# A change to a kernel

A Trainium2 kernel in Tile. Each change is traced through the code before it is run; then its result is given, and at the end why.

## The inputs

From the reference program:

~~~python
D_MODEL = 2048
BATCH = 1
SEQ = 256
DEPTH = 2
N_A_LAYERS = DEPTH // 2
N_B_LAYERS = DEPTH - N_A_LAYERS
EPS = 1e-6
GLA_HEADS = 4
GLA_KEY_DIM = D_MODEL // 2
GLA_VAL_DIM = D_MODEL
GLA_HEAD_K = GLA_KEY_DIM // GLA_HEADS
GLA_HEAD_V = GLA_VAL_DIM // GLA_HEADS
GLA_GATE_RANK = 16
GLA_GATE_NORMALIZER = 16.0
GLA_CHUNK = 64
MOBA_HEADS = 16
MOBA_HEAD_DIM = D_MODEL // MOBA_HEADS
MOBA_BLOCK = 256
MOBA_TOPK = 3
MOBA_Q_CHUNK = 32
REL_BUCKETS = 32
REL_MAX_DISTANCE = 128
FFN_HIDDEN = ((8 * D_MODEL // 3 + 255) // 256) * 256
CONV_WIDTH = 3
kernel_name = "yoco_gla_moba_convffn_t5bias"
_drawn_inputs = setup_inputs
def setup_inputs(seed: int = 0) -> dict:
    key = jax.random.key(seed)
    ks = jax.random.split(key, 21)
    f32 = jnp.float32
    def nrm(k, shape, scale):
        return jax.random.normal(k, shape, f32) * scale
    def gain(k, shape):
        return 1.0 + 0.02 * jax.random.normal(k, shape, f32)
    D, KD, VD, R = D_MODEL, GLA_KEY_DIM, GLA_VAL_DIM, GLA_GATE_RANK
    HD = MOBA_HEADS * MOBA_HEAD_DIM
    F = FFN_HIDDEN
    return {
        "x": nrm(ks[0], (BATCH, SEQ, D), 1.0),
        "gla_norm": gain(ks[1], (N_A_LAYERS, D)),
        "gla_w_in": nrm(ks[2], (N_A_LAYERS, D, 2 * KD + 2 * VD), D ** -0.5),
        "gla_gk_w1": nrm(ks[3], (N_A_LAYERS, D, R), D ** -0.5),
        "gla_gk_w2": nrm(ks[4], (N_A_LAYERS, R, KD), R ** -0.5),
        "gla_gk_b": nrm(ks[5], (N_A_LAYERS, KD), 0.1),
        "gla_o_norm": gain(ks[6], (N_A_LAYERS, GLA_HEAD_V)),
        "gla_w_out": nrm(ks[7], (N_A_LAYERS, VD, D), VD ** -0.5),
        "kv_norm": gain(ks[8], (D,)),
        "kv_w": nrm(ks[9], (D, 2 * HD), D ** -0.5),
        "k_norm_w": gain(ks[10], (MOBA_HEAD_DIM,)),
        "moba_norm": gain(ks[11], (N_B_LAYERS, D)),
        "moba_w_q": nrm(ks[12], (N_B_LAYERS, D, HD), D ** -0.5),
        "moba_q_norm": gain(ks[13], (N_B_LAYERS, MOBA_HEAD_DIM)),
        "moba_w_out": nrm(ks[14], (N_B_LAYERS, HD, D), HD ** -0.5),
        "rel_bias": nrm(ks[15], (REL_BUCKETS, MOBA_HEADS), 0.2),
        "ffn_norm": gain(ks[16], (DEPTH, D)),
        "ffn_w_up": nrm(ks[17], (DEPTH, D, 2 * F), D ** -0.5),
        "ffn_conv_w": nrm(ks[18], (DEPTH, CONV_WIDTH, 2 * F), CONV_WIDTH ** -0.5),
        "ffn_conv_b": nrm(ks[19], (DEPTH, 2 * F), 0.02),
        "ffn_w_down": nrm(ks[20], (DEPTH, F, D), F ** -0.5),
    }
def setup_inputs(seed=0):
    import zlib
    import numpy as np
    out = dict(_drawn_inputs(seed))
    spreads = {}
    factors = {'gla_o_norm': 4.389,
     'kv_norm': 8.0,
     'k_norm_w': 8.0,
     'moba_norm': 8.0,
     'moba_q_norm': 8.0,
     'ffn_norm': 3.051,
     'ffn_conv_b': 3.02,
     'rel_bias': 3.101}
    for name, (base, spread) in spreads.items():
        noise = np.random.default_rng([zlib.crc32(name.encode()), seed]).standard_normal(out[name].shape)
        drawn = base * np.exp(spread * noise) if base else spread * noise
        out[name] = __import__('jax').numpy.asarray(drawn.astype(out[name].dtype))
    for name, factor in factors.items():
        out[name] = (out[name] * factor).astype(out[name].dtype)
    return out
~~~

## The kernel

This version passes the check below. Parts that the changes do not touch are left out, as marked.

~~~python
import math
from contextlib import ExitStack, nullcontext
import concourse.bass as bass
import concourse.tile as tile
from concourse import mybir
from concourse._compat import with_exitstack
F32 = mybir.dt.float32
F32R = mybir.dt.float32r
I32 = mybir.dt.int32
AF = mybir.ActivationFunctionType
OP = mybir.AluOpType
AX = mybir.AxisListType
PSUM = bass.MemoryType.PSUM
DRAM = bass.MemoryType.DRAM
D = 2048
S = 256
KT = D // 128
NP = KT // 2
KD = 1024
VD = 2048
GH = 4
HV = VD // GH
MH = 16
F = 5632
FT = F // 128
EPS = 1e-6
NEG = -3.0e38
C_GN, C_KVN, C_MN, C_FN, C_ON, C_KN, C_QN, C_CW = 0, 16, 32, 48, 80, 84, 85, 86
C_CB = C_CW + 2 * 3 * 2 * FT
NC_COLS = C_CB + 2 * 2 * FT
def _order(text):
    words = text.replace("|", " ").split()
    return [(int(k.rstrip("+")), k.endswith("+")) for k in words], len(text.split("|")[1].split())
EARLY = (1, 3, 5, 7, 9, 11, 13)
ORDERS = {
# ... lines 36 to 46 left out
DIRECT = ("k", "mq", "g", "up")
BLOCKS = (0, 4, 8, 12, 16)
GROUPS = [j for j in range(FT // 2) if j not in BLOCKS and j - 1 not in BLOCKS]
TURNS = ((0, (1, 2)), (0, (1, 2)), (1, (0, 1)), (1, (0, 1)), (1, (1, 2)), (1, (1, 2)))
class WeightStream:
    AHEAD = 2
    def __init__(self, tc, raw, parts):
        self.tc, self.nc, self.raw, self.parts = tc, tc.nc, raw, parts
        self.chunks, self.halves = [], []
        self.tiles, self.split = {}, {}
        self.n_dma = self.n_split = 0
        self.cuts, self.lead, self.deep, self.free = {}, {}, set(), set()
        self.sums, self.slot, self.first = {}, None, []
        self.latest = []
    def add(self, w, g, cols):
        for c0 in range(0, cols, 2048):
            n = min(2048, cols - c0)
            for o in range(0, n, 1024):
                self.halves.append((len(self.chunks), o, "plain"))
            self.chunks.append((w, g, c0, n))
    def add_quads(self, w, g, order, deep, free):
        first = len(self.halves)
        for i, (_, seven) in enumerate(order[0]):
            c = len(self.chunks)
            self.halves += ([(c, 0, "b11"), (c, 1024, "wide"), (c, 0, "t13"), (c, 0, "t24")] if seven else
                            [(c, 0, "wide"), (c, 1024, "wide")])
            self.chunks.append((w, g, 2048 * i, 2048))
        if deep:
            self.deep.update(range(first, len(self.halves)))
        if free:
            self.free.update(range(first, len(self.halves)))
    def _dma(self, upto):
        while self.n_dma < min(upto, len(self.chunks)):
            w, g, c0, n = self.chunks[self.n_dma]
            t = self.raw.tile([128, 2048], F32, name="wraw")
            for a, b in self.cuts.get(self.n_dma, ((0, n),)):
                rows = w[g, 128 * c0:128 * (c0 + n)].rearrange("(p c) -> p c", p=128)
                self.nc.sync.dma_start(t[:, a:b], rows[:, a:b])
                for job in self.lead.get((self.n_dma, a), ()):
                    job()
            self.tiles[self.n_dma] = t
            self.n_dma += 1
    def _sums(self, c):
        V, src = self.nc.vector, self.tiles[c]
        t13, t24 = (self.slot([128, 1024], F32, k) for k in ("t13", "t24"))
        V.tensor_sub(t13, src[:, 512:1536], src[:, 0:1024])
        V.tensor_add(t24[:, :512], t13[:, 512:], src[:, :512])
        V.tensor_sub(t24[:, 512:], src[:, 1536:], t24[:, :512])
        self.sums[c] = {"t13": t13, "t24": t24}
    def behind(self):
        stack = ExitStack()
        for ins in self.latest:
            stack.enter_context(self.tc.issue_after(ins))
        return stack
    def in_order(self, n, engine):
        return self.tc.issue_after(self.latest[engine]) if n not in self.free and self.latest else nullcontext()
    def prefetch(self, i):
        nc = self.nc
        while self.n_split < len(self.halves):
# ... lines 106 to 109 left out
            self._dma(c + 1)
            for c_, _, kind_ in self.halves[n:n + (5 if n in self.deep else 3)]:
                if kind_ == "b11" and c_ not in self.sums:
                    self._dma(c_ + 1)
                    self._sums(c_)
            src = self.sums[c][kind] if kind in ("t13", "t24") else self.tiles[c][:, o:o + 1024]
            if kind == "b11":
                src = src[:, :512]
            if kind != "plain" and n % 4 == 3 or n in self.deep and n % 2:
                hi, lo = self.slot([128, 1024], F32R, "whi"), self.slot([128, 1024], F32R, "wlo")
            else:
                hi = self.parts.tile([128, 1024], F32R, name="whi")
                lo = self.parts.tile([128, 1024], F32R, name="wlo")
            for a, b in ((0, 512), (512, 1024)) if n < 2 else ((0, src.shape[1]),):
                with self.tc.issue_after(self.first[min(n, 1)]) if n + a else nullcontext():
                    with self.in_order(n, 0):
                        one = nc.scalar.copy(hi[:, a:b], src[:, a:b])
                with self.in_order(n, 1):
                    two = nc.vector.tensor_sub(lo[:, a:b], src[:, a:b], hi[:, a:b].bitcast(F32))
                self.latest = [one.ins, two.ins]
            self.split[n] = (hi, lo)
            self.n_split += 1
            if kind == "t24":
                del self.sums[c]
            if kind == "wide" and o == 1024 or kind == "plain" and (
                    self.n_split == len(self.halves) or self.halves[self.n_split][0] != c):
                del self.tiles[c]
                self._dma(c + 4)
    def get(self, i):
        self.prefetch(i)
        return self.split.pop(i)
@with_exitstack
def trunk(ctx: ExitStack, tc: tile.TileContext, xT, x0g, x_tok, cst, msk, w1p, w2a, w_k, w_qa, w_v2, w_v, w_gs, w_g, w_go,
# ... lines 143 to 145 left out
    V, A, T = nc.vector, nc.scalar, nc.tensor
    keep = ctx.enter_context(tc.tile_pool(name="keep", bufs=1))
    big = ctx.enter_context(tc.tile_pool(name="big", bufs=38))
    raw = ctx.enter_context(tc.tile_pool(name="raw", bufs=3))
    parts = ctx.enter_context(tc.tile_pool(name="parts", bufs=3))
    tmp = ctx.enter_context(tc.tile_pool(name="tmp", bufs=7))
    small = ctx.enter_context(tc.tile_pool(name="small", bufs=2))
    banks = ctx.enter_context(tc.tile_pool(name="banks", bufs=8, space=PSUM))
    dram = ctx.enter_context(tc.tile_pool(name="dram", bufs=1, space=DRAM))
    def slot(shape, dt, name):
        return big.tile(shape, dt, name=name, tag="slot")
    def temp(name, shape=(128, 2, S), dt=F32):
        return tmp.tile(list(shape), dt, name=name, tag="temp")
    def bank(name, shape):
        return banks.tile(list(shape), F32, name=name, tag="bank")
    def accs():
        return [bank(f"acc{t}", (128, 512)) for t in range(2)]
    ws = WeightStream(tc, raw, parts)
    plan = [(w_v2, 1, 16384), (w_v, 2, 8192), (w_k, "k", None), (w_qa, 2, 8192), (w_gs, "g", None), (w_g, 2, 8192), (w_go, "go", None),
            (w_up0s, w_up0, "up"), (w_dn0, "dn0", None),
            (w_mq, (0,), 8192), (w_mqs, "mq", None), (w_mq, (1,), 8192), (w_kk, 4, 8192), (w_kv, 4, 8192), (w_mo, "mo", None),
            (w_up1s, w_up1, "up"), (w_dn1, "dn1", None)]
    for w, groups, cols in plan:
        if cols == "up":
            for J in range(FT // 2):
                if J in BLOCKS:
                    ws.add_quads(w, BLOCKS.index(J), ORDERS["up"][BLOCKS.index(J)], False, False)
                elif J in GROUPS:
                    ws.add(groups, GROUPS.index(J), 8192)
            continue
        if cols is None:
            for g, order in enumerate(ORDERS[groups]):
                ws.add_quads(w, g, order, groups in ("go", "mo"), groups == "mo")
            continue
        for g in range(groups) if isinstance(groups, int) else groups:
            ws.add(w, g, cols)
    ws.slot = slot
    hs = [slot([128, 2, 2, S], F32, f"h{p}") for p in range(NP // 2)]
    h = [hs[p // 2][:, p % 2] for p in range(NP)]
    cs = keep.tile([128, NC_COLS], F32, name="cs")
    mk = keep.tile([128, 256], F32, name="mk")
    ones = keep.tile([128, 128], F32R, name="ones")
    kqw = keep.tile([128, 1], F32, name="kqw")
    mhalf = keep.tile([128, 8], F32, name="mhalf")
# ... lines 190 to 199 left out
    def load_x(p, i=slice(0, 2), queue=nc.sync):
        return queue.dma_start(h[p][:, i], xT[p].rearrange("a (b c) -> a b c", b=2)[:, i])
    begun = A.dma_start(h0[:, 0], x0g)
    with tc.issue_after(begun.ins):
        begun = load_x(0, 1, A)
    with tc.issue_after(begun.ins):
        A.preload_act_table_set("natural_log_exp_and_others")
        load_x(1, queue=A)
    ws.cuts = {0: ((0, 512), (512, 1024), (1024, 2048)), 1: ((0, 1024), (1024, 2048))}
    ws.lead[2, 0] = [lambda: nc.sync.dma_start(cs[:, :C_CW], cst[:, :C_CW])]
    for p, at in ((2, (1, 1024)), (3, (2, 0)), (4, (3, 0)), (5, (4, 0)), (6, (5, 0)), (7, (6, 0))):
        ws.lead.setdefault(at, []).append(lambda p=p: load_x(p))
    w1f = slot([128, KT, 16], F32, "w1f")
    w2s = slot([17, KD], F32, "w2s")
    def load_rest():
        nc.sync.dma_start(w1f.rearrange("a b c -> a (b c)"), w1p)
        nc.sync.dma_start(w2s, w2a)
        nc.sync.dma_start(cs[:, C_CW:], cst[:, C_CW:])
        nc.sync.dma_start(mk, msk)
    def load_rows(c):
        xt.append(slot([128, 2, 512], F32, "xt"))
        nc.sync.dma_start(xt[c], x_tok[:, :, 512 * c:512 * c + 512].rearrange("t p f -> p t f"))
    xt = []
    for c in range(4):
        ws.lead.setdefault((5 + c, 0), []).append(lambda c=c: load_rows(c))
    ws.lead[9, 0] = [load_rest]
    ws._dma(3)
    ident = mk[:, 0:128]
    tri = mk[:, 128:256].bitcast(I32)
    def col(c):
        return gn[:, c - C_GN:c - C_GN + 1] if C_GN <= c < C_GN + KT else cs[:, c:c + 1]
    def make_xw(p, c, name, src):
        x = slot([128, 2, 2 * S], F32R, name)
        for i in range(2):
            n = col(c + 2 * p + i)
            if not ws.first:
                hi = V.tensor_scalar(x[:, i, :S], src[:, i, :], n, None, op0=OP.mult)
            else:
                hi = A.activation(x[:, i, :S], src[:, i, :], AF.Copy, scale=n)
            ws.first.append(hi.ins)
            V.scalar_tensor_tensor(x[:, i, S:], src[:, i, :], n, x[:, i, :S].bitcast(F32),
                                   op0=OP.mult, op1=OP.subtract)
        return x
    def spread_sum(ps, sq):
        halves_ = temp("sum_parts", dt=F32R)
        split(halves_[:, 0], halves_[:, 1], sq)
        for i in range(2):
            T.matmul(ps, ones, halves_[:, i], start=i == 0, stop=i == 1)
    cur = [0]
    later = []
    def after(steps, job):
        later.append((cur[0] + steps, job))
    def step():
        due = [job for at, job in later if at <= cur[0]]
        later[:] = [(at, job) for at, job in later if at > cur[0]]
        for job in due:
            job()
        halves_ = ws.get(cur[0])
        cur[0] += 1
        return halves_
    def gemm_tok(xs, groups=1, evacuate=lambda ps: ps):
        out_ = [accs() for _ in range(groups)]
        for q0 in range(0, KT, 2):
            for ps in out_:
                hi, lo = step()
                for ks in ((0,), (1,)) if cur[0] < 3 and groups > 1 else ((0, 1),):
                    tiles_ = [(q0 + k, t, k * 512) for k in ks for t in range(2)]
                    for x0 in (0, S):
                        for kt, t, c in tiles_:
                            T.matmul(ps[t], xs(kt)[:, x0 + 128 * t:x0 + 128 * t + 128], hi[:, c:c + 512],
                                     start=kt == 0 and x0 == 0, stop=False)
                    for kt, t, c in tiles_:
                        T.matmul(ps[t], xs(kt)[:, 128 * t:128 * t + 128], lo[:, c:c + 512],
                                 start=False, stop=kt == KT - 1)
        got = out_ if groups > 1 else evacuate(out_[0])
        ws.prefetch(cur[0])
        return got
    def behind(job):
        with ws.behind():
            job()
    def combine(k, halves_, into, wait=0):
        (a0, a1), (b0, b1) = halves_
        t = temp("comb", (128, 4, 128))
        V.tensor_add(t[:, 0], a1, b1)
        V.tensor_sub(t[:, 1], t[:, 0], a0)
        V.tensor_sub(t[:, 2], a0, a1)
        V.tensor_sub(t[:, 3], b0, t[:, 1])
        def rounded():
            c = slot([128, 4, 2, 128], F32R, "comb")
            split(c[:, :, 0], c[:, :, 1], t)
            into[k] = c
        if wait:
            after(wait, lambda: behind(rounded))
        else:
            rounded()
    def combine_parts(k, xs, into, wait=0):
        t = temp("whole")
        V.tensor_add(t, xs[k][:, :, :S], xs[k][:, :, S:])
        combine(k, [(t[:, i, :128], t[:, i, 128:]) for i in range(2)], into, wait)
    def combine_late(k, xs, into):
        behind(lambda: combine_parts(k, xs, into, 2))
    def sevens(name):
        return {k for order, _ in ORDERS[name] for k, seven in order if seven}
    def down(name, xs, combos, res, done, jobs, only=None):
        for b, (order, n_tail) in enumerate(ORDERS[name]):
            if only not in (None, b):
                continue
            loaded = (name, b) != ("dn1", 1)
            new = [k for k, seven in order if seven and k not in combos]
            todo = {i: list(js) for i, js in jobs.get(b, {}).items()}
            for k in new:
                at = next(i for i, (k_, _) in enumerate(order) if k_ == k)
                back, make = {"dn": (4, combine_late), "up": (2, combine_late)}.get(name[:2], (2, combine_parts))
                todo.setdefault(max(at - back, 0), []).append(lambda k=k, make=make: make(k, xs, combos))
            p = {}
            left = dict.fromkeys(range(1, 9), 0)
            for k, seven in order:
                for n in ((1, 5, 7, 6, 4, 3, 2) if seven else (2, 3, 4, 8, 2, 3, 4, 8)):
                    left[n] += 3
            begun = set()
            def prods(*todo, apart=()):
                w = step()
                for n, _, _ in todo:
                    if n not in p:
                        p[n] = bank(f"p{n}", (128, 512))
                turns = [(xi, wi, job) for xi, wi in ((0, 0), (1, 0), (0, 1)) for job in todo]
                if apart:
                    turns.sort(key=lambda turn: apart.index(turn[2][0]))
                for xi, wi, (n, x, f) in turns:
                    left[n] -= 1
                    T.matmul(p[n], x[xi], w[wi][:, 512 * f:512 * f + 512], start=n not in begun, stop=left[n] == 0)
                    begun.add(n)
            def part(k, i, t):
                x = xs[k][:, i, 128 * t:]
                return x[:, :128], x[:, S:S + 128]
            def comb(k, f):
                return combos[k][:, f, 0], combos[k][:, f, 1]
            last = max(i for i, (k, seven) in enumerate(order) if seven)
            for i, (k, seven) in enumerate(order[:-n_tail]):
                for job in todo.get(i, ()):
                    job()
                if seven:
# ... lines 342 to 344 left out
                    prods((6, comb(k, 1), 0), (4, part(k, 1, 1), 1))
                else:
                    for a in range(2):
                        prods(*((n, part(k, a, t), f)
                                for n, t, f in ((2, 0, a), (3, 0, 1 - a), (4, 1, a), (8, 1, 1 - a))))
                if i == last and name not in DIRECT:
                    kept = [slot([128, 2, 512], F32, "kept") for _ in range(2)] if loaded else []
                    for f, x in enumerate(kept):
                        for t in range(2):
                            nc.gpsimd.dma_start(x[:, t], res(t, 2 * b + f))
                    r = [temp(f"c{n}", (128, 512)) for n in range(4)]
                    A.copy(r[0], p[1])
                    V.tensor_add(r[1], r[0], p[6])
# ... lines 358 to 363 left out
            for f, ns in enumerate(((2, 4), (3, 8))):
                for i, (k, _) in enumerate(order[-n_tail:]):
# ... lines 366 to 368 left out
                    prods(*((n, part(k, a, t), a) for a in range(2) for t, n in enumerate(ns)),
                          apart=ns if final else ())
                    if i == 0 and name not in DIRECT and loaded:
                        with ws.behind():
                            for t in range(2):
                                V.tensor_add(r[2 * t + f], r[2 * t + f], kept[f][:, t])
                if f:
                    ws.prefetch(cur[0])
                if name in DIRECT:
                    if f == 0:
                        r = [temp(f"c{n}", (128, 512)) for n in range(4)]
                        A.copy(r[0], p[1])
                        V.tensor_add(r[1], r[0], p[6])
# ... lines 382 to 396 left out
    def rows(xs):
        return lambda kt: xs[kt // 2][:, kt % 2, :]
    def split(dst_hi, dst_lo, src):
        A.copy(dst_hi, src)
        V.tensor_sub(dst_lo, src, dst_hi.bitcast(F32))
    class Norm:
        def __init__(self, c, name, woven=False):
            self.c, self.name, self.is_woven, self.xs = c, name, woven, []
            self.ss = small.tile([128, 2, 4], F32, name="ss_n")
        def operand(self, p, src):
            self.xs.append(make_xw(p, self.c, self.name, src))
        def square(self, t, c, src):
            A.activation(temp("junk", (128, 512)), src, AF.Square, accum_out=self.ss[:, t, c:c + 1])
        def close(self):
            m = small.tile([128, 2], F32, name="m_n")
            self.col = small.tile([128, 2], F32, name="col_n")
            V.tensor_reduce(m, self.ss, axis=AX.X, op=OP.add)
            V.tensor_scalar(m, m, 1.0 / D, EPS, op0=OP.mult, op1=OP.add)
            nc.gpsimd.tensor_tensor(self.col, m, mhalf[:, :2], op=OP.pow)
        def weave(self):
            self.woven = small.tile([128, 2], F32, name="woven_n")
            for t in range(2):
                for i in range(4):
                    q = 2 * (i % 2) + t
                    A.copy(self.woven[32 * i:32 * i + 32, t:t + 1], self.col[32 * q:32 * q + 32, i // 2:i // 2 + 1])
        def spread(self, to):
            d = temp("diag", (128, 2, 128))
            for t in range(2):
                V.tensor_scalar(d[:, t], ident, self.col[:, t:t + 1], None, op0=OP.mult)
            ps = bank("row", (128, S))
            spread_sum(ps, d.rearrange("p a b -> p (a b)"))
            A.copy(to, ps[:to.shape[0]])
# ... lines 429 to 442 left out
    vg = [[slot([128, 2, 512], F32R, f"vg{hd}") for t in range(2)] for hd in range(GH)]
    def split_rows(v, src, scale):
        A.activation(v[:, 0, :], src, AF.Copy, scale=scale)
        V.scalar_tensor_tensor(v[:, 1, :], src, scale, v[:, 0, :].bitcast(F32), op0=OP.mult, op1=OP.subtract)
    def v_out(v, ps, n):
        r0, r1 = (n.col[:, t:t + 1] for t in range(2))
        split_rows(v[0], ps[0], r0)
        A.activation(v[1], ps[1], AF.Copy, scale=r1)
    def mix(out_, v, n, ph, pl, p1):
        vh, vl = v[0][:, 0, n:n + 128], v[0][:, 1, n:n + 128]
        T.matmul(out_, vh, ph, start=True, stop=False)
        T.matmul(out_, vh, pl, start=False, stop=False)
        T.matmul(out_, vl, ph, start=False, stop=False)
        T.matmul(out_[:, 128:], v[1][:, n:n + 128], p1, start=False, stop=True)
    def turned(name, groups, a=4, t=2):
        scratch_ = dram.tile([groups, 4, 32, 4, a * t * 32], F32, name=name)
        def fresh():
            return slot([128, 4, a, t, 32], F32, "z")
        def square(z, src, t):
            V.transpose(z[:, :, :, t].rearrange("p q a c -> p a q c"), src.rearrange("p (a q c) -> p a q c", q=4, c=32))
        def store(g, z):
            nc.gpsimd.dma_start(scratch_[g].rearrange("i r q x -> (i r) (q x)"),
                                z.rearrange("p q a t c -> p (q a t c)"))
        def load(g):
            f = slot([128, 4, a * t * 32], F32, "turned")
            for q in range(4):
                nc.gpsimd.dma_start(f[32 * q:32 * q + 32], scratch_[g][:, :, q].rearrange("i r x -> r i x"))
            return f.rearrange("p i (a t c) -> p a t i c", a=a, t=t)
        def through(g, z, jobs, fetch=2):
            got = {}
            after(1, lambda: store(g, z))
            after(fetch, lambda: got.update(f=load(g)))
            def run(job):
                with ws.behind():
                    job(got["f"])
            for lag, job in jobs:
                after(lag, lambda job=job: run(job))
        return fresh, square, through
    w1s = [slot([128, 8, 128], F32R, f"w1s{i}") for i in range(2)]
# ... lines 482 to 492 left out
    def gate_rank():
        zps = bank("z", (128, 512))
        for kt in range(KT):
            T.matmul(zps, w1s[kt // 8][:, kt % 8, :], xs(kt), start=kt == 0, stop=kt == KT - 1)
        zt, zl = temp("zt", (16, S)), temp("zl", (16, S))
        A.copy(zt, zps[:16, S:])
        A.copy(zl, zps[32:48, :S])
# ... lines 500 to 505 left out
    def gate_logits(hd):
        gp = bank("gk", (128, 2, S))
        for i in range(2):
            T.matmul(gp[:, i, :], w2t[:, (2 * hd + i) * 128:(2 * hd + i + 1) * 128], zst,
                     start=True, stop=True)
        gp = gp.rearrange("p a b -> p (a b)")
        A.activation(la[hd // 2][:, hd % 2], gp, AF.Abs)
        A.activation(ng[hd // 2][:, hd % 2], gp, AF.Relu, scale=-1.0 / 16.0)
    def gate_decay():
        for i in range(2):
            A.activation(la[i], la[i], AF.Exp, scale=-1.0)
        for i in range(2):
            A.activation(la[i], la[i], AF.Ln, bias=1.0)
            V.scalar_tensor_tensor(la[i], la[i], -1.0 / 16.0, ng[i], op0=OP.mult, op1=OP.subtract)
        for hd in range(GH):
            V.tensor_tensor_scan(bt[hd // 2][:, hd % 2], smask, la[hd // 2][:, hd % 2], 0.0, OP.mult, OP.add)
    def gate_split():
        for i in range(2):
            split(w1s[i][:, :, :16], w1s[i][:, :, 32:48], w1f[:, 8 * i:8 * i + 8, :])
        A.copy(w2t[0:17], w2s)
        A.copy(w2t[64:81], w2s)
        V.tensor_sub(w2t[32:49], w2s, w2t[0:17].bitcast(F32))
    def v_gla(hd, ps):
        for t in range(2):
            split_rows(vg[hd][t], ps[t], nrm.col[:, t:t + 1])
    after(18, gate_split)
    after(21, gate_rank)
# ... lines 533 to 539 left out
        after(0, lambda hd=hd, ps=ps: v_gla(hd, ps))
    def chunks(t):
        return t.rearrange("p a (c j) -> p a c j", j=64)
    def tiles(t):
        return t.rearrange("p a (c j) -> p a c j", j=128)
    kie, qq, dec = [], [], []
    def blocks(t):
        return t.rearrange("p (t i c) -> p t i c", t=2, i=4)
    def ordered(name, f, scale):
        w = temp(name)
        for i in range(2):
            A.activation(blocks(w[:, i]), f[:, i], AF.Copy, scale=scale[i] if isinstance(scale, list) else scale)
        return w
    def chunks(t):
        return t.rearrange("p a (c j) -> p a c j", j=64)
    def tiles(t):
        return t.rearrange("p a (c j) -> p a c j", j=128)
    kie, qq, dec = [], [], []
    def keys(hd, f):
        k = ordered("k", f, 1.0)
        b = bcum[hd]
        d = small.tile([128, 2, 4], F32, name="dec", bufs=4)
        last = chunks(b)[:, :, :, 63:64]
        A.activation(d[:, :, :, None], last, AF.Exp)
        ke = slot([128, 2, 2, 2, 128], F32, "kie")
        qk = slot([128, 2, 2 * S], F32, "qq")
        eb = temp("eb")
        A.activation(eb, b, AF.Exp, scale=-1.0)
        V.tensor_mul(ke[:, :, :, 0, :], tiles(k), tiles(eb))
        A.copy(ke[:, :, :, 1, 64:], ke[:, :, :, 0, 64:])
        db = temp("db")
        V.tensor_sub(chunks(db), last.to_broadcast([128, 2, 4, 64]), chunks(b))
        A.activation(db, db, AF.Exp)
        V.tensor_mul(ke[:, :, :, 1, :64], tiles(k)[:, :, :, :64], tiles(db)[:, :, :, :64])
        V.tensor_mul(qk[:, :, 384:448], ke[:, :, 0, 1, :64], d[:, :, 1:2].to_broadcast([128, 2, 64]))
        V.tensor_mul(qk[:, :, 448:512], k[:, :, 64:128], db[:, :, 64:128])
        kie.append(ke)
        qq.append(qk)
        dec.append(d)
    def queries(hd, f):
        q = ordered("q", f, 1.0)
        eb = temp("eb")
        A.activation(eb, bcum[hd], AF.Exp)
        qk = qq[hd]
        V.tensor_mul(qk[:, :, :S], q, eb)
        A.copy(qk[:, :, 256:320], qk[:, :, 128:192])
        V.tensor_mul(qk[:, :, 320:384], qk[:, :, 192:256], dec[hd][:, :, 2:3].to_broadcast([128, 2, 64]))
    def evacuated(ps, scale):
        z = fresh()
        for t in range(2):
            tok = temp("tok", (128, 512))
            A.activation(tok, ps[t], AF.Copy, scale=scale[:, t:t + 1])
            square(z, tok, t)
        return z
    fresh, square, through = turned("keys", 2)
    zs = {}
    def key_rows(t, g, x):
        if t == 0:
            zs[g] = fresh()
        A.activation(x, x, AF.Copy, scale=nrm.col[:, t:t + 1])
        square(zs[g], x, t)
        if t:
            through(g, zs[g], [(8 + i, lambda f, hd=2 * g + i, i=i: keys(hd, f[:, 2 * i:2 * i + 2]))
                               for i in range(2)])
    x_sums = {}
    down("k", nrm.xs, x_sums, None, key_rows, {})
    att = slot([128, 2, 512], F32, "att")
    nc.gpsimd.memset(att, 0.0)
    heads = [{} for _ in range(GH)]
    def gla_scores(hd):
# ... lines 610 to 621 left out
        ar = slot([128, 2, 384], F32R, "attr")
        split(ar[:, 0], ar[:, 1], at[:, 0:384])
        heads[hd]["p"] = ar
    def gla_values(hd):
        p, v = heads[hd].pop("p"), vg[hd]
        o = slot([128, 2, 512], F32, "o")
        ss = small.tile([128, 2], F32, name="ss_o", bufs=4)
        for t, parts_ in enumerate((((0, 0),), ((1, 0), (2, 1)))):
# ... lines 630 to 633 left out
            A.copy(o[:, t, :], op)
            A.activation(temp("junk", (128, 512)), op, AF.Square, accum_out=ss[:, t:t + 1])
        r = small.tile([128, 2], F32, name="r_o", bufs=4)
        V.tensor_scalar(r, ss, 1.0 / HV, EPS, op0=OP.mult, op1=OP.add)
        nc.gpsimd.tensor_tensor(r, r, mhalf[:, :2], op=OP.pow)
        heads[hd]["o"], heads[hd]["r"] = o, r
    col16 = small.tile([128, 2], F32, name="col16", bufs=1)
    V.tensor_scalar(col16, nrm.col, 1.0 / 16.0, None, op0=OP.mult)
    fresh, square, through = turned("queries", 2)
    for g in range(2):
        z = gemm_tok(xs, 1, lambda ps: evacuated(ps, col16))
        jobs = []
        for i in range(2):
            hd = 2 * g + i
            jobs += [(8 + i, lambda f, hd=hd, i=i: queries(hd, f[:, 2 * i:2 * i + 2]))]
            after((10, 22)[g] + i, lambda hd=hd: gla_scores(hd))
            after((12, 24)[g] + i, lambda hd=hd: gla_values(hd))
        through(g, z, jobs)
    go, go_sums = [], {}
    def gated(c, f):
        g = ordered("g", f[:, 2 * (c % 2):], [col(C_ON + 2 * (c % 2) + i) for i in range(2)])
        gx = slot([128, 2, 2 * S], F32R, "go")
        split(gx[:, :, :S], gx[:, :, S:], g)
        if c in sevens("go"):
            combine(c, [(g[:, i, :128], g[:, i, 128:]) for i in range(2)], go_sums)
        go.append(gx)
    def gate(hd, ps):
        z = fresh()
        for t in range(2):
            g = temp("tok", (128, 512))
            A.activation(g, ps[t], AF.Silu, scale=nrm.col[:, t:t + 1])
            V.scalar_tensor_tensor(g, heads[hd]["o"][:, t, :], heads[hd]["r"][:, t:t + 1], g,
                                   op0=OP.mult, op1=OP.mult)
            square(z, g, t)
        return z
    fresh, square, through = turned("gates", GH)
    zg = {}
    def gate_rows(t, hd, g):
        if t == 0:
            zg[hd] = fresh()
        A.activation(g, g, AF.Silu, scale=nrm.col[:, t:t + 1])
        V.scalar_tensor_tensor(g, heads[hd]["o"][:, t, :], heads[hd]["r"][:, t:t + 1], g, op0=OP.mult, op1=OP.mult)
        square(zg[hd], g, t)
        if t:
            through(hd, zg[hd], [(8 + hd + 2 * i, lambda f, c=2 * hd + i: gated(c, f)) for i in range(2)])
    down("g", nrm.xs, x_sums, None, gate_rows, {})
    for hd in (2, 3):
        z = gemm_tok(xs, 1, lambda ps: gate(hd, ps))
        through(hd, z, [(8 + hd + i, lambda f, c=2 * hd + i: gated(c, f)) for i in range(2)])
    def lag_of(J):
        if J + 1 in BLOCKS:
            order, n_tail = ORDERS["up"][BLOCKS.index(J + 1)]
            pairs = sum(seven for _, seven in order)
            return 2 * len(order) + 2 * pairs if pairs > 1 else 2 * (len(order) - n_tail) + 2 * pairs + 2
        if J - 1 in BLOCKS:
            return 13
        return 9 if J < FT // 2 - 2 else 8
    def ffn(layer, nrm, then):
        xs = rows(nrm.xs)
        hid, sums = [], {}
        whole = [None, None]
        cw = C_CW + layer * 3 * 2 * FT
        cb = C_CB + layer * 2 * FT
        turned = dram.tile([FT // 2, 16, 32, 4, 64], F32, name=f"turned{layer}")
        def square(ps):
            z = slot([128, 16, 2, 32], F32, "z")
            for t in range(2):
                tok = temp("tok", (128, 512))
                A.activation(tok, ps[t], AF.Copy, scale=nrm.woven[:, t:t + 1])
                V.transpose(z[:, :, t, :], tok.rearrange("p (a b) -> p a b", b=32))
            return z
        def store(J, z):
            nc.gpsimd.dma_start(turned[J].rearrange("(a i) r q c -> (i r) a (q c)", a=4),
                              z.rearrange("p (a q) t c -> p a (q t c)", a=4))
        def load(J):
            f = slot([128, 4, S], F32, "upT")
            for q in range(4):
                nc.gpsimd.dma_start(f[32 * q:32 * q + 32].rearrange("p a (i c) -> p (a i) c", i=4),
                                  turned[J][:, :, q, :].rearrange("a r c -> r a c"))
            return f
        def convolve(j, t):
            au = temp("au")
            with ws.behind():
                for i in range(2):
                    n = i * FT + j
                    A.activation(au[:, i, :], t[:, i, :], AF.Identity, bias=col(cb + n),
                                 scale=col(cw + 2 * 2 * FT + n))
            for i in range(2):
                n = i * FT + j
                V.scalar_tensor_tensor(au[:, i, 1:], t[:, i, :S - 1], col(cw + 2 * FT + n), au[:, i, 1:],
                                       op0=OP.mult, op1=OP.add)
                V.scalar_tensor_tensor(au[:, i, 2:], t[:, i, :S - 2], col(cw + n), au[:, i, 2:],
                                       op0=OP.mult, op1=OP.add)
            A.activation(au[:, 0, :], au[:, 0, :], AF.Silu)
            V.tensor_mul(au[:, 0, :], au[:, 0, :], au[:, 1, :])
            if j % 2 == 0:
                hid.append(slot([128, 2, 2 * S], F32R, "hid"))
            split(hid[-1][:, j % 2, :S], hid[-1][:, j % 2, S:], au[:, 0, :])
            whole[j % 2] = (au[:, 0, :128], au[:, 0, 128:])
            if j % 2 and j // 2 in EARLY:
                combine(j // 2, whole, sums)
        f, first = {}, {}
        def onto(J, z):
            lag = lag_of(J)
            after(1, lambda: store(J, z))
            after(lag - 7, lambda: f.update({J: load(J)}))
            for i in range(2):
                after(lag + 2 * i, lambda i=i: convolve(2 * J + i, f[J][:, 2 * i:2 * i + 2, :]))
        def up_rows(t, J, x):
            if t == 0:
                first[J] = slot([128, 16, 2, 32], F32, "z")
            A.activation(x, x, AF.Copy, scale=nrm.woven[:, t:t + 1])
            V.transpose(first[J][:, :, t, :], x.rearrange("p (a b) -> p a b", b=32))
            if t:
                onto(J, first[J])
        x_sums = {}
        for J in range(FT // 2):
            if J in BLOCKS:
                b = BLOCKS.index(J)
                down("up", nrm.xs, x_sums, None, lambda t, c, x: up_rows(t, J + c - 2 * b, x), {}, b)
            elif J in GROUPS:
                onto(J, gemm_tok(xs, 1, square))
        then(hid, sums)
    def scratch(name):
        t = dram.tile([2, 128, D], F32, name=name)
        return lambda a, c: t[a, :, 512 * c:512 * c + 512]
    def onward(nrm, keep_row, parked=None):
        sums = {}
        def done(t, c, x):
            sums[t, c] = x
            nc.gpsimd.dma_start(keep_row(t, c), x)
            nrm.square(t, c, x)
        def back(q):
            tp = bank("hf", (128, 2, S))
            for i in range(2):
                for t in range(2):
                    f = 128 * (q % 2 * 2 + i)
                    to = tp[:, i, 128 * t:128 * t + 128]
                    if nrm.is_woven:
                        to = tp[:, i, :].rearrange("p (t i c) -> p i t c", t=2, i=4)[:, 2 * t:2 * t + 2]
                    T.transpose(to, sums[t, q // 2][:, f:f + 128], ident)
            nrm.operand(q, tp)
            if parked is not None:
                x = temp("hf")
                A.copy(x, tp)
                nc.gpsimd.dma_start(parked[q], x.rearrange("a b c -> a (b c)"))
        return done, back
    def middle(name, xs, combos, res, nrm, keep_row, at, feature_major, parked=None):
        done, back = onward(nrm, keep_row, parked)
        jobs = {}
        for q, (b, i) in enumerate(at):
            jobs.setdefault(b, {}).setdefault(i, []).append(lambda q=q: back(q))
        down(name, xs, combos, res, done, jobs)
        for q in range(len(at), NP):
            after(1 if feature_major else q - 3, lambda q=q: back(q))
        after(2 if feature_major else 3, nrm.close)
        if feature_major:
            after(3, nrm.weave)
    rows1, rows2, rows3 = scratch("rows1"), scratch("rows2"), scratch("rows3")
    hspill = dram.tile([NP, 128, 2 * S], F32, name="hspill")
    def from_input(t, c):
        return x_tok[t, :, 512 * c:512 * c + 512]
    def last_down(hid, sums):
        def done(t, c, x):
            (A if t and c % 2 else nc.sync).dma_start(out[t, :, 512 * c:512 * c + 512], x)
        down("dn1", hid, sums, rows3, done, {})
    n_ffn = Norm(C_FN, "xw", True)
    middle("go", go, go_sums, from_input, n_ffn, rows1, TURNS, True)
    n_q = Norm(C_MN, "xw")
    ffn(0, n_ffn, lambda hid, sums: middle("dn0", hid, sums, rows1, n_q, rows2,
                                            ((1, 1), (1, 2), (1, 2), (1, 2)), False, hspill))
    V.scalar_tensor_tensor(kqw, col(C_KN), 128.0 ** -0.5, col(C_QN), op0=OP.mult, op1=OP.mult)
    bias, bias_from = [], []
    bscr = dram.tile([MH, 384], F32, name="bscr")
    def bias_inputs():
        oh = slot([32, 384], F32, "oh")
        rl = small.tile([32, MH], F32, name="rl", bufs=1)
        nc.gpsimd.dma_start(oh, onehot)
        nc.gpsimd.dma_start(rl, rel)
        bias_from.extend((oh, rl))
    def bias_rows():
        oh, rl = bias_from
        bp = bank("biasrow", (MH, 384))
        T.matmul(bp, rl, oh, start=True, stop=True)
        brow = temp("brow", (MH, 384))
        A.copy(brow, bp)
        V.memset(brow[:, 0:127], NEG)
        nc.gpsimd.dma_start(bscr, brow)
    def bias_load(g):
        t = slot([128, 4, S], F32, "bias")
        s = bscr[:]
        nc.gpsimd.dma_start(t, bass.AP(tensor=s.tensor, offset=s.offset + 4 * g * 384,
                                       ap=[[1, 128], [384, 4], [1, S]]))
        bias.append(t)
    head_z, head_square, head_through = turned("heads", 8)
    def head_rows(t_, sq, t, src):
        r = n_q.col[:, t:t + 1]
        A.activation(sq[:, t, :], src, AF.Square, scale=r)
        A.activation(t_[:, t, :], src, AF.Copy, scale=r)
    def head_norm(ps, name):
        t_, sq = slot([128, 2, 512], F32, name), slot([128, 2, 512], F32, "hsq")
        for t in range(2):
            head_rows(t_, sq, t, ps[t])
        return head_scaled(t_, sq)
    def head_scaled(t_, sq):
        ss = small.tile([128, 8], F32, name="ss")
        V.tensor_reduce(ss, sq.rearrange("p t (h d) -> p (t h) d", d=128), axis=AX.X, op=OP.add)
        V.tensor_scalar(ss, ss, 1.0 / 128, EPS, op0=OP.mult, op1=OP.add)
        rr = small.tile([128, 8], F32, name="rr")
        nc.gpsimd.tensor_tensor(rr, ss, mhalf, op=OP.pow)
        u = t_.rearrange("p t (h d) -> p (t h) d", d=128)
        V.tensor_mul(u, u, rr[:, :, None].to_broadcast([128, 8, 128]))
        z = head_z()
        for t in range(2):
            head_square(z, t_[:, t], t)
        return z
    def features(x, f, scale, t0):
        A.activation(f[0].rearrange("p a (i c) -> p a i c", i=4), x[:, :, 0], AF.Copy, scale=scale)
        for c in range(2):
            w = temp("feat", (128, 2, S - 128 * t0))
            for i in range(2):
                A.activation(w[:, i].rearrange("p (t i c) -> p t i c", i=4, c=32), x[:, 2 * c + i, t0:], AF.Copy,
                             scale=scale)
            split(f[1][c][:, :, 0, :], f[1][c][:, :, 1, :], w)
    qf, kf, ox, ox_sums = [], [], [], {}
    pts, p0s, p1s = [], [], []
    prob_z, prob_square, prob_through = turned("probs", MH // 2, 3)
    def softmax(hd):
# ... lines 862 to 865 left out
        for i, (a, b) in enumerate(((0, 0), (0, 1), (1, 0))):
            T.matmul(sp[:, 128:384], q1[:, a, :], k1[:, b, :], start=i == 0, stop=i == 2)
        s = temp("s", (128, 384))
        st = small.tile([128, 4], F32, name="st")
        bt = bias[hd // 4][:, hd % 4, :]
        for t, (c0, c1) in enumerate(((0, 128), (128, 384))):
            n = c1 - c0
            rev = bass.AP(tensor=bt.tensor, offset=bt.offset + n - 1, ap=[bt.ap[0], [-1, n]])
            V.tensor_tensor_reduce(s[:, c0:c1], sp[:, c0:c1], rev, -1.0, 3.0e38, OP.add, OP.min,
                                   st[:, t:t + 1])
            A.activation(s[:, c0:c1], s[:, c0:c1], AF.Exp, bias=st[:, t:t + 1], scale=-1.0,
                         accum_out=st[:, 2 + t:3 + t])
        V.reciprocal(st[:, 2:4], st[:, 2:4])
        for t, (c0, c1) in enumerate(((0, 128), (128, 384))):
            V.tensor_scalar(s[:, c0:c1], s[:, c0:c1], st[:, 2 + t:3 + t], None, op0=OP.mult)
        if hd % 2 == 0:
            pts.append(prob_z())
        prob_square(pts[-1], s, hd % 2)
        if hd % 2:
# ... lines 885 to 887 left out
    def spread_weights(hd, f):
        if hd % 8 == 0:
            p1s.append(slot([128, 8, 128], F32, "p1"))
        if hd % 2 == 0:
            p0s.append(slot([128, 2, 2, S], F32R, "p0"))
        hi, lo = (p0s[-1][:, hd % 2, i].rearrange("p (a i c) -> p a i c", a=2, i=4) for i in range(2))
        split(hi, lo, f[:, :2])
        A.copy(p1s[-1][:, hd % 8].rearrange("p (i c) -> p i c", i=4), f[:, 2])
    def values(v, p):
# ... lines 897 to 901 left out
        o = slot([128, 2, 2 * S], F32R, "ox")
        split(o[:, :, :S], o[:, :, S:], op)
        if p in sevens("mo"):
            w = slot([128, 2, S], F32, "ow")
            A.copy(w, op)
            def sums():
                with ws.behind():
                    combine(p, [(w[:, i, :128], w[:, i, 128:]) for i in range(2)], ox_sums)
            after(2, sums)
        ox.append(o)
    xkv = []
    values_at = [cur[0] + 66 + 8 + 3]
# ... lines 914 to 918 left out
    def fetch(m):
        hf.append(slot([128, 2, 2, S], F32, "hf"))
        for q in (0, 1):
            nc.gpsimd.dma_start(hf[m][:, q], hspill[2 * m + q].rearrange("a (b c) -> a b c", b=2))
    for m in range(NP // 2):
        after(18 + m, lambda m=m: fetch(m))
    for p in range(NP):
        after(26 + p, lambda p=p: xkv.append(make_xw(p, C_KVN, "xkv", hf[p // 2][:, p % 2])))
    xs = rows(n_q.xs)
    q8, rows_of = [], {}
    def q_features(g, z):
        if g % 2 == 0:
            q8.append(slot([128, 8, 128], F32, "q0"))
        q1 = slot([128, 4, 2, 128], F32R, "q1")
        f = (q8[-1][:, g % 2 * 4:g % 2 * 4 + 4], (q1[:, 0:2], q1[:, 2:4]))
        qf.append(f)
        head_through(g, z, [(11, lambda x: features(x, f, 1.0, 1))])
    def q_rows(t, c, x):
        if t == 0:
            rows_of[c] = slot([128, 2, 512], F32, "q"), slot([128, 2, 512], F32, "hsq")
        head_rows(*rows_of[c], t, x)
        if t:
            q_features(1 + c, head_scaled(*rows_of[c]))
    q_features(0, gemm_tok(xs, 1, lambda ps: head_norm(ps, "q")))
    down("mq", n_q.xs, {}, None, q_rows, {})
    q_features(3, gemm_tok(xs, 1, lambda ps: head_norm(ps, "q")))
    xs = rows(xkv)
    for g in range(4):
# ... lines 947 to 949 left out
        f = (k8[:, g % 2 * 4:g % 2 * 4 + 4], [slot([128, 2, 2, S], F32R, f"k1{c}") for c in range(2)])
        kf.append(f)
        head_through(4 + g, z, [(10, lambda x, f=f: features(x, f, kqw, 0))])
        for i in range(4):
# ... lines 954 to 964 left out
def _chunks(w):
    import numpy as np
    g, _, n = w.shape
    full = n // 2048 * 2048
    body = w[:, :, :full].reshape(g, 128, full // 2048, 2048).transpose(0, 2, 1, 3).reshape(g, -1)
    return np.ascontiguousarray(np.concatenate([body, w[:, :, full:].reshape(g, -1)], axis=1))
def _groups(w, width):
    k, n = w.shape
    return _chunks(w.reshape(k // 128, 128, n // width, width).transpose(2, 1, 0, 3)
                   .reshape(n // width, 128, -1))
def _both_groups(w):
    k, _ = w.shape
    return _chunks(w.reshape(k // 256, 2, 128, 2, 512).transpose(2, 0, 3, 1, 4).reshape(1, 128, -1))
def _quads(w, orders):
    import numpy as np
    k, n = w.shape
    q = w.reshape(k // 256, 2, 128, n // 1024, 2, 512).transpose(3, 2, 0, 1, 4, 5)
    q = np.stack([q[..., 0, 0, :], q[..., 0, 1, :], q[..., 1, 1, :], q[..., 1, 0, :]], axis=3)
    rows_ = []
    for g, (order, n_tail) in enumerate(orders):
        body, tail = (q[g][:, [k for k, _ in part]] for part in (order[:-n_tail], order[-n_tail:]))
        tail = tail[:, :, [0, 3, 1, 2]].reshape(128, n_tail, 2, 2, 512).transpose(0, 2, 1, 3, 4)
        rows_.append(np.concatenate([body.reshape(128, -1), tail.reshape(128, -1)], axis=1))
    return _chunks(np.stack(rows_))
def _pairs(w):
    k, n = w.shape
    return w.reshape(k, 2, n // 256, 128).transpose(0, 2, 1, 3).reshape(k, n)
def _columns(w, starts, width):
    import numpy as np
    w = _pairs(w)
    return np.concatenate([w[:, 512 * j:512 * j + width] for j in starts], axis=1)
def _buckets():
    import numpy as np
    d = np.arange(256)
    big = 16 + (np.log(np.maximum(d, 1).astype(np.float32) / np.float32(16))
                / np.float32(math.log(8.0)) * np.float32(16)).astype(np.int32)
    b = np.where(d < 16, d, np.minimum(big, 31))
    oh = np.zeros((32, 384), np.float32)
    oh[b, 127 + d] = 1.0
    return oh
def kernel(**inputs):
# ... lines 1006 to 1009 left out
    def cols(v):
        return np.ascontiguousarray(v.reshape(-1, 128).T)
    def slab(t):
        return np.ascontiguousarray(t.reshape(NP, 2, 128, S).transpose(0, 2, 1, 3)).reshape(NP, 128, 2 * S)
# ... lines 1014 to 1019 left out
    msk = np.concatenate([np.eye(128, dtype=np.float32),
                          (i[None, :] >= i[:, None]).astype(np.float32)], axis=1)
    xT = slab(np.ascontiguousarray(a["x"][0].T))
    arrays = {
# ... lines 1024 to 1052 left out
    args = [nc.dram_tensor(n, v.shape, mybir.dt.from_np(v.dtype), kind="ExternalInput").ap()
            for n, v in arrays.items()]
    args.append(nc.dram_tensor("out_0_dram", (2, 128, D), F32, kind="ExternalOutput").ap())
    with tile.TileContext(nc, schedule_with_timeline_sim=True) as tc:
        trunk(tc, *args)
    r = run_bass_kernel_spmd(nc, [arrays], core_ids=[0])
# ... lines 1059 to 1061 left out
~~~

## The check

Each version is built for the chip and then run in the instruction-level simulator with its race detector on. The run must end, and the outputs must be finite and agree with the reference within bounds. A version can fail by a data race, a semaphore race, a deadlock, NaN or inf, wrong values, a read of memory that it has not written, or a refusal by the build. The simulator fills memory that was never written with NaN and refuses most reads of bytes that still belong to an earlier tile. Tile gives a tile its slot at its first write; tiles of one tag take their slots in the order in which the code first writes them, while other ready work may be reordered; a deadlock over slots is found when the kernel is built.

## Change 1, to the kernel above

~~~diff
--- before.py
+++ after.py
@@ -687,11 +687,10 @@
             return 2 * len(order) + 2 * pairs if pairs > 1 else 2 * (len(order) - n_tail) + 2 * pairs + 2
         if J - 1 in BLOCKS:
             return 13
-        return 9 if J < FT // 2 - 2 else 8
+        return 9 if J < FT // 2 - 2 else 7
     def ffn(layer, nrm, then):
         xs = rows(nrm.xs)
         hid, sums = [], {}
-        whole = [None, None]
         cw = C_CW + layer * 3 * 2 * FT
         cb = C_CB + layer * 2 * FT
         turned = dram.tile([FT // 2, 16, 32, 4, 64], F32, name=f"turned{layer}")
@@ -711,34 +710,38 @@
                 nc.gpsimd.dma_start(f[32 * q:32 * q + 32].rearrange("p a (i c) -> p (a i) c", i=4),
                                   turned[J][:, :, q, :].rearrange("a r c -> r a c"))
             return f
-        def convolve(j, t):
-            au = temp("au")
-            with ws.behind():
-                for i in range(2):
-                    n = i * FT + j
-                    A.activation(au[:, i, :], t[:, i, :], AF.Identity, bias=col(cb + n),
-                                 scale=col(cw + 2 * 2 * FT + n))
+        def taps(j, t, au):
             for i in range(2):
                 n = i * FT + j
-                V.scalar_tensor_tensor(au[:, i, 1:], t[:, i, :S - 1], col(cw + 2 * FT + n), au[:, i, 1:],
+                A.activation(au[i][:, j % 2, :], t[:, i, :], AF.Identity, bias=col(cb + n),
+                             scale=col(cw + 2 * 2 * FT + n))
+            for i in range(2):
+                n = i * FT + j
+                u = au[i][:, j % 2]
+                V.scalar_tensor_tensor(u[:, 1:], t[:, i, :S - 1], col(cw + 2 * FT + n), u[:, 1:],
                                        op0=OP.mult, op1=OP.add)
-                V.scalar_tensor_tensor(au[:, i, 2:], t[:, i, :S - 2], col(cw + n), au[:, i, 2:],
+                V.scalar_tensor_tensor(u[:, 2:], t[:, i, :S - 2], col(cw + n), u[:, 2:],
                                        op0=OP.mult, op1=OP.add)
-            A.activation(au[:, 0, :], au[:, 0, :], AF.Silu)
-            V.tensor_mul(au[:, 0, :], au[:, 0, :], au[:, 1, :])
-            if j % 2 == 0:
-                hid.append(slot([128, 2, 2 * S], F32R, "hid"))
-            split(hid[-1][:, j % 2, :S], hid[-1][:, j % 2, S:], au[:, 0, :])
-            whole[j % 2] = (au[:, 0, :128], au[:, 0, 128:])
-            if j % 2 and j // 2 in EARLY:
-                combine(j // 2, whole, sums)
+        def product(au):
+            A.activation(au[0], au[0], AF.Silu)
+            V.tensor_mul(au[0], au[0], au[1])
+        def hidden(J, au):
+            hid.append(slot([128, 2, 2 * S], F32R, "hid"))
+            split(hid[-1][:, :, :S], hid[-1][:, :, S:], au[0])
+            if J in EARLY:
+                combine(J, [(au[0][:, i, :128], au[0][:, i, 128:]) for i in range(2)], sums, 1)
+        def convolve(J, t):
+            au = temp("gate"), temp("value")
+            behind(lambda: taps(2 * J, t[:, 0:2, :], au))
+            after(2, lambda: behind(lambda: taps(2 * J + 1, t[:, 2:4, :], au)))
+            after(3, lambda: behind(lambda: product(au)))
+            after(4, lambda: behind(lambda: hidden(J, au)))
         f, first = {}, {}
         def onto(J, z):
             lag = lag_of(J)
             after(1, lambda: store(J, z))
-            after(lag - 7, lambda: f.update({J: load(J)}))
-            for i in range(2):
-                after(lag + 2 * i, lambda i=i: convolve(2 * J + i, f[J][:, 2 * i:2 * i + 2, :]))
+            after(max(lag - 7, 2), lambda: f.update({J: load(J)}))
+            after(lag, lambda: convolve(J, f[J]))
         def up_rows(t, J, x):
             if t == 0:
                 first[J] = slot([128, 16, 2, 32], F32, "z")
~~~

### Trace

1. The diff in order.
 - `lag_of`: the last two groups (J = 20, 21) go from lag 8 to 7.
 - `whole = [None, None]` goes.
 - `convolve` becomes `taps`, `product`, `hidden` and a driver. One "au" temp per feature tile becomes a "gate" and a "value" temp per J (tag "temp", 7 buffers), held over several steps. `hid` and its split are written later, once per J. `combine` gets wait 1.
 - `onto`: the load is queued at `max(lag - 7, 2)`, and there is one `convolve(J, f[J])`.
 No bank, explicit semaphore or DRAM shape changes.

2. Names. Does anything still need `whole`? Its readers were the two lines in the old `convolve`, both removed; `temp("whole")` in `combine_parts` is only a string. `behind(job)` is defined in `trunk` above `ffn` and enters `ws.behind()`. `au`, `t` and `J` are function parameters or locals, so no lambda sees a later loop value. `combine` takes `wait` as its fourth argument, and 1 is passed there.

3. Shapes. `temp("gate")` defaults to [128, 2, 256] F32.
 - `au[i][:, j % 2, :]` is [128, 256], matching `t[:, i, :]`, where `t` is `f[J][:, 0:2, :]` for j = 2J and `[:, 2:4, :]` for 2J+1. Those are the slices the old code passed.
 - `n = i * FT + j` is unchanged, so gate and value columns stay matched.
 - The shifted operands are 255 and 254 wide on both sides, and the in-place operand has the same addresses as the output.
 - `split(hid[-1][:, :, :S], hid[-1][:, :, S:], au[0])` is [128, 2, 256] three times; the halves of `hid` [128, 2, 512] are fully covered.
 - All operands are SBUF fp32 or F32R from ScalarE and VectorE, starting at partition 0.

4. Writes before reads within one J. With lag 9: store at 1, load at 2, `taps(2J)` at 9, `taps(2J+1)` at 11, `product` at 12, `hidden` at 13. Plane 0 of both temps is written at 9 and plane 1 at 11, so `product` over both planes reads only written bytes. `f[J]` enters the dictionary at step 2. With lag 7, `max(0, 2)` gives 2, still behind the store at 1; without the max, load would have been traced before store. With lag 13 the load is at 6. Tile orders the DRAM store before the load, and the tap and product accesses, from the tile accesses.

5. Is `hid` appended in J order, as `hid[k]` demands? The hidden step is end + lag + 4.
 - After block 0, ending at 0: J=0 at 11, J=1 at 17. J=2 ends its gemm (8 steps) at 8, so 8+9+4 = 21. J=3 precedes block 4, and its lag reaches the block's tail or end, after 21 since it ends at 16; J=4 ends in that block's tail, then adds 13, so it follows J=3.
 - Middle, after block 16: J=16 at 10, J=17 at 17, J=18 at 21, J=19 at 29.
 - End: J=20 ends at 24, hidden at 35; J=21 ends at 32, hidden at 43.
 The order is increasing throughout, so `sums[J]` and `hid[J]` agree with the old `j // 2` indexing.

6. Does the down projection index `hid` too early? Counted from its start, `hid[20]` is appended in step 3 and `hid[21]` in step 11; previously `hid[21]` was appended in step 8 and completed in step 10. The pass has 22 entries of two or four steps each, at least 44 steps in a block. `ORDERS` is left out, so the position of 20 and 21 is not visible; only an order naming 21 among its first few entries would reach it. The combinations for J in `EARLY`, at most 13, are rounded one step after `hidden`, well before the pass begins. Nothing printed puts 21 that early.

7. Can seven temps run out? That could be a deadlock over slots, the main suspicion.
 - Plain stretch: groups are 8 steps apart and a pair lives 9 to 13. Two "tok" temps appear at 8 and 16. The peak is 2 or 3.
 - After a block: J at 7 to 11 after block 0 and at 6 to 10 after the others, J+1 at 13 to 17. In step 13, gate J+1 and value J+1 are live; gate J is counted too, though it ended earlier. With "comb" that is 4. In step 17, `convolve(J+2)` was queued first, so gate J+1, gate J+2 and value J+2 are live, again 4 with "comb". The two toks at 16 join one pair and a possible comb: at most 5.
 - Block tail, group before the block: if `pairs > 1`, the pair starts after the block. Otherwise it starts at tail step 2 and meets `r`'s four temps: 6. When `hidden` makes "comb", the value temp is already released, so still 6.
 - Block body, group two before: its pair lives in block steps 1 to 5 beside any `combine_late` temps. These are made only for entries absent from `x_sums`, which all blocks share, and each comb lasts two steps. Exact counts need `ORDERS`.
 - Down start: J=20 lives from step -1 to 3, J=21 from 7 to 11, neither in `EARLY`. The four `c` temps come later in the block.
 No count formed from printed lines exceeds 7.

8. The "slot" tag, 38 buffers. For most groups `upT` is live from lag-7 to lag+2 as before; for J=20, 21 the interval 1..10 shrinks to 2..9. `hid` begins at lag+4 rather than lag, and its comb at lag+5 rather than lag+2. Each new interval lies inside the old one, so demand for "slot" does not rise anywhere in code order.

9. Can `behind` make a cycle? It ties new ScalarE and VectorE work behind `latest`, split instructions traced earlier. Their buffers are freed by matmuls already traced, whose banks are freed by evacuations already traced. With step 7's counts, all these edges point backwards in code.

10. Numerics and reuse. `product` applies Silu to both planes after every tap has been added, then multiplies by value: the same formula on [128, 512]. `rounded` reads its own comb temp, not gate, so gate may be released after `hidden`. The Trainium skill's VectorE page warns that pipeline drain does not make a same-engine read after a write safe; the taps chain is such a case, and the waits are generated by Tile from the overlapping accesses.

11. Weighing. The riskiest new access is holding gate and value across five steps in a seven-buffer pool; it is closed by the value temp ending at `product` and by lags that keep pairs apart, with at most 6 beside the four `c` temps. Early indexing of `hid[21]` remains a small risk because `ORDERS` is unseen, as do the block-body counts. The expected result is a pass.

Verdict before the run: it passes the check (chance of passing: 85 in 100).

### Result

The version passed the check.

## Why change 1 passed

A near version produced NaN or inf:

~~~text
NonfiniteError: turned0_3286 has 32768 nan elements, 100%
~~~

From that version to this one:

~~~diff
--- before.py
+++ after.py
@@ -741,5 +741,5 @@
             lag = lag_of(J)
             after(1, lambda: store(J, z))
-            after(lag - 7, lambda: f.update({J: load(J)}))
+            after(max(lag - 7, 2), lambda: f.update({J: load(J)}))
             after(lag, lambda: convolve(J, f[J]))
         def up_rows(t, J, x):
~~~

The riskiest line is the load of the last two groups. `lag_of` now returns 7 for J = 20 and 21, so `lag - 7` is 0, while the store is queued by `after(1, lambda: store(J, z))`. `step()` runs a job once `at <= cur[0]`, so an offset of 0 puts the load one step before the store. Before the change, lag 8 gave offset 1 for both, and the store, queued first, ran first.

`max(lag - 7, 2)` puts the load one step after the store; the tap jobs at offset 7 still find `f[J]`.

The near version lacked only that `max`. Its message counts 32768 NaN elements, 100%, in `turned0`. One load DMA reads `turned[J][:, :, q, :]`, which is 16 × 32 × 64 = 32768 elements, so a whole slice was unwritten. J = 20 is likely the first hit; the message does not name the group.

The rule, from the code and the check's NaN fill: dependencies follow traced order, so a load traced before its store waits for nothing.

The other risk, gate and value temps held for several steps in seven buffers, is eased because value is last read in `product`, at lag + 3. The build's success shows no slot deadlock.

On a chip. No chip run of this version is shown, and a pass in the simulator leaves that open.

The trace in hindsight. The forecast was right. Step 4 decided it: "without the max, load would have been traced before store" is exactly what the near run shows.

Step 7 has a false count: "With "comb" that is 4" at step 13. The block's first J is 0, 4, 8, 12 or 16, none in `EARLY`, so no comb arises there, and gate J has ended by then, so the count is 2. The conclusion is unaffected.

Step 5's time for a block's first J, step 6's early use of `hid[21]`, and step 7's tail and body counts rest on left-out lines or `ORDERS`. Step 6's "only an order naming 21 among its first few entries would reach it" is also too narrow: for names that begin with "dn", `down` calls `combine_late` on a new seven-product entry four entries ahead of its place, so a later position of 21 could index `hid` too early as well. The pass settles those doubts for this build: no early index and no slot deadlock.

To carry over. When a lag that also schedules a DRAM round trip is shortened, recompute every offset derived from it for the shortest case and check that the load is still traced after its store.
